# A change to a kernel

A Trainium2 kernel in raw Bass. Each change is traced through the code before it is run; then its result is given, and at the end why.

## The inputs

From the reference program:

~~~python
D_MODEL = 2048
BATCH = 1
SEQ = 256
DEPTH = 1
DEC_BATCH = 8
DEC_SEQ = 4
PAST_LEN = 2048
PAGE_SIZE = 128
LRU_WIDTH = D_MODEL // 2
POOL_WIDTH = D_MODEL - LRU_WIDTH
MIX_WIDTH = LRU_WIDTH + POOL_WIDTH
LRU_HEADS = 8
LRU_HEAD_DIM = LRU_WIDTH // LRU_HEADS
CONV_WIDTH = 4
LRU_C = 8.0
POOL_WINDOWS = (2, 4, 8, 16)
POOL_GROUPS = len(POOL_WINDOWS)
POOL_GROUP_DIM = POOL_WIDTH // POOL_GROUPS
POOL_HIST = max(POOL_WINDOWS) - 1
PEER_HEADS = 8
PEER_NKEYS = 128
PEER_EXPERTS = PEER_NKEYS * PEER_NKEYS
PEER_TOPK = 16
PEER_DKEY = 256
PEER_DHALF = PEER_DKEY // 2
PEER_BLOCK = 128
N_MOD = 6
EPS = 1e-6
kernel_name = 'hymba_rglru_pool_peer_adaln_step'
~~~

The reference program's inputs, by name, type and shape:

~~~text
x_prompt: float32 [1, 256, 2048]
x_sample: float32 [8, 4, 2048]
c_prompt: float32 [1, 2048]
c_sample: float32 [8, 2048]
state_conv: float32 [1, 8, 3, 1024]
state_lru: float32 [1, 8, 1024]
state_pool: float32 [1, 8, 15, 1024]
w_ada: float32 [1, 2048, 12288]
b_ada: float32 [1, 12288]
norm1_g: float32 [1, 2048]
w_in: float32 [1, 2048, 3072]
conv_w: float32 [1, 4, 1024]
conv_b: float32 [1, 1024]
lru_wa: float32 [1, 8, 128, 128]
lru_ba: float32 [1, 8, 128]
lru_wx: float32 [1, 8, 128, 128]
lru_bx: float32 [1, 8, 128]
lru_lambda: float32 [1, 1024]
pool_w: float32 [1, 4, 256, 256]
pool_b: float32 [1, 4, 256]
pool_scale: float32 [1, 1024]
gnorm_lru_g: float32 [1, 1024]
gnorm_pool_g: float32 [1, 1024]
w_out: float32 [1, 2048, 2048]
norm2_g: float32 [1, 2048]
peer_wq: float32 [1, 2048, 2048]
peer_keys: float32 [1, 8, 2, 128, 128]
peer_u: float32 [1, 16384, 2048]
peer_v: float32 [1, 16384, 2048]
final_g: float32 [2048]
~~~

## The kernel

This version passes the check below. Parts that the changes do not touch are left out, as marked.

~~~python
import numpy as np
import concourse.bass as bass
from concourse import mybir
from contextlib import ExitStack, contextmanager
F = mybir.dt.float32
FR = mybir.dt.float32r
I32 = mybir.dt.int32
U32 = mybir.dt.uint32
ALU = mybir.AluOpType
ACT = mybir.ActivationFunctionType
AX = mybir.AxisListType
P = 128
D = 2048
DC = D // P
SEQ = 256
NB, NS = 8, 4
T = SEQ + NB * NS
NC = 1 + NB
CPAD = 32
LC = 8
CW = 4
HIST = 15
WINDOWS = (2, 4, 8, 16)
HEADS, TOPK = 8, 16
# ... lines 25 to 27 left out
CL = CAT + NB * CS
# ... lines 29 to 31 left out
PL = PAT + NB * PS
# ... lines 33 to 35 left out
RAW, SPL = 4, 2
NZ = 24
ORDER = [("ada", m, k) for m in range(5) for k in range(DC)] + [("z", n) for n in range(NZ)]
QORDER = [("a", k) for k in range(DC)] + [("q", n) for n in range(DC)]
_ada = [("ada", m, k) for m in range(2, 6) for k in range(DC)]
FRONT = [("blk", m, b, k) for b in range(4) for m in (1, 0) for k in range(4)]
def _then(n, *units):
    FRONT.extend(units)
    FRONT.extend(_ada[:n])
    del _ada[:n]
_then(3)
_then(2, ("z", 0), ("z", 1))
for _n in range(2, NZ):
    _then(1 + _n % 2 if 2 < _n < 20 else 0, ("z", _n))
_then(2)
_then(2, ("o", 0), ("o", 1))
for _n in range(2, DC):
    _then(2 if _n in (2, 13) else 1 if _n < 13 else 0, ("o", _n))
_then(7)
_then(0, ("q", 0), ("q", 1))
for _n in range(2, DC):
    _then(1 if 3 < _n < 13 else 0, ("q", _n))
M0 = len(FRONT)
_z, _out, _q = ([FRONT.index((k, n)) for n in range(m)] for k, m in (("z", NZ), ("o", DC), ("q", DC)))
SPECIAL = (_z[0], _z[1], _q[0], _q[1])
ZP = NZ + 2 * DC
EG = 8
NG = P // EG
EARLY = (0, 1, 2, 3)
V0 = M0 + P
NU = V0 + P
TCH = 16
NCH = T // TCH
BT = 8
NBT = T // BT
ROUTE_US = 3.7
GATE0_AT = 116
TILES = ((0, 1), (2,), (3,), (4,), (5,), (6,), (7,), ())
POOL_AT = [_z[10], _z[10], _z[10] + 1, _z[11] - 1, _z[11], _z[11], _z[11] + 1, _z[12]]
LRUW_AT = POOL_AT[7] + 1
CONV_AT = [_z[12], _z[12] + 1, _z[13], _z[13] + 1, _z[14] + 1, _z[15], _z[16], _z[16] + 1]
LRU_AT = [max(LRUW_AT + 3 + c, CONV_AT[c] + 2) for c in range(8)]
TAIL_AT = _z[18]
LAST = _z[23]
SCANS_AT = _z[19]
# ... lines 81 to 95 left out
def rank(u):
    return u - sum(1 for v in SPECIAL if v < u) - sum(1 for v in AUX if v < u)
# ... lines 98 to 101 left out
BY_RANK = [u for u in range(NU) if u not in SPECIAL and u not in AUX]
def issue_at(u):
    if u in _z[2:]:
        return _z[_z.index(u) - 2] - 0.5
    return {_out[0]: _z[22] - 0.5, _out[1]: _z[23] - 0.5}.get(u, u)
ISSUES = sorted((u for u in range(NU) if u not in SPECIAL), key=issue_at)
# ... lines 108 to 145 left out
class Chain:
    def __init__(self, eng, sem):
        self.eng, self.sem, self.n, self.base = eng, sem, 0, None
    def done(self, ins):
        ins.then_inc(self.sem, 1)
        self.n += 1
    def wait(self):
        self.eng.wait_ge(self.sem, self.n if self.base is None else self.base + (self.n - self.start))
    def link(self, ins):
        self.done(ins)
        self.wait()
    @contextmanager
    def loop(self, first, end, per):
        count = end - first
        with self.eng.Fori(first, end) as i:
            self.start = self.n
            self.base = i * per + (self.n - first * per)
            yield i
# ... lines 164 to 173 left out
def hybrid_step(nc, w_stream, vecs_d, c_d, hist_d, x_d, lruw_d, poolw_d, keys_d,
                o_y, o_conv, o_lru, o_pool):
    ctx = ExitStack()
    with ctx:
# ... lines 178 to 194 left out
        epsc = sb("epsc", [P, 1])
        rstd = sb("rstd", [P, 2, T])
        soft = sb("soft", [P, 6, LC])
# ... lines 198 to 200 left out
        csil = sb("csil", [P, DC, CPAD])
# ... lines 202 to 204 left out
            mix = sb("mix", [P, MIXN], F, early)
        gates_in = sb("gates_in", [P, 2, NCH, EG * TCH])
        gw_hi = sb("gw_hi", [P, 2, EG, T], FR)
# ... lines 208 to 213 left out
        def bank(b, n=512, at=0):
            return ps[:, b * 512 + at:b * 512 + at + n]
# ... lines 216 to 219 left out
        def carve(n):
            at[0] += n
            assert at[0] <= MIXN
            return at[0] - n
        xc_o, wts_o, _ = carve(2538), carve(2048), carve(22)
        ra_o, ii_o = carve(LC * CL), carve(LC * PL)
        pcat_o, ucat_o, gate_o = carve(LC * PL), carve(LC * CL), carve(LC * T)
        assert ra_o == DC * T
        def view(o, *dims):
            n = int(np.prod(dims))
            v = mix[:, o:o + n]
            if len(dims) == 2:
                return v.rearrange("p (a b) -> p a b", b=dims[1])
            if len(dims) == 3:
                return v.rearrange("p (a b c) -> p a b c", b=dims[1], c=dims[2])
            return v
        pcat, ucat = view(pcat_o, LC, PL), view(ucat_o, LC, CL)
        gate, hist = view(gate_o, LC, T), view(gate_o, NHIST)
        xc_f, sB = view(xc_o, LC, CL), view(xc_o, 6, PL)
        ra_f, dd = view(ra_o, LC, CL), view(ra_o, LC, T)
        ii_f, sA = view(ii_o, LC, CL), view(ii_o, LC, PL)
        xc, ra, ii = xc_f[:, :, 0:XL], ra_f[:, :, 0:XL], ii_f[:, :, 0:XL]
        poolw = view(wts_o, 4, 2, 2 * P)
        lruw = view(wts_o, 2, LC, P)
        tanhs = ucat[:, :, 0:XL]
        y_pool, y_lru = view(pcat_o, LC, T), view(ucat_o, LC, T)
        psq = view(gate_o, LC, T)
        lsq, lsq7 = view(wts_o, LC - 1, T), view(pcat_o + LC * T, 1, T)
        pl_hi, pl_lo = gw_hi[:, 0], gw_hi[:, 1]
        work1 = view(xc_o, DC, T)
        work2 = view(pcat_o, DC, T)
        modrow = view(carve(512), 512)
        own_raw = {_z[0]: view(ra_o, 2048), _z[1]: view(ra_o + 2048, 2048), _q[0]: view(wts_o, 2048), _q[1]: view(gate_o, 2048)}
        x_raw = x[:, :, :].rearrange("p c t -> p (c t)")
        def raw_of(u):
            if u in AUX:
                i = AUX.index(u) % XRAW
                return x_raw[:, 2048 * i:2048 * i + 2048]
            return own_raw[u] if u in SPECIAL else raw[:, slot(u), :]
        hist_conv = view(gate_o, LC, NB, CW - 1)
        hist_pool = view(gate_o + LC * NB * (CW - 1), LC, NB, HIST)
        at[0] = 0
        qT = view(carve(DC * T), DC, T)
        keysT = view(carve(2048), DC, P)
        sc = view(carve(2048), DC, P)
        sc2 = view(carve(2 * P), 2, P)
        eq = view(carve(2 * TOPK * NCAND), 2, TOPK, NCAND)
        topv = view(carve(2 * HEADS * TOPK), HEADS, 2, TOPK)
        topi = view(carve(2 * HEADS * TOPK), HEADS, 2, TOPK)
        topf = view(carve(2 * HEADS * TOPK), HEADS, 2, TOPK)
        cand = view(carve(HEADS * NCAND), HEADS, NCAND)
        cidx = view(carve(HEADS * NCAND), HEADS, NCAND)
        cand2 = view(carve(2 * NCAND), 2, NCAND)
        best = view(carve(P), HEADS, TOPK)
        bpos = view(carve(P), HEADS, TOPK)
        bposf = view(carve(P), HEADS, TOPK)
        eidx = view(carve(P), HEADS, TOPK)
        eint = view(carve(P), P)
        eint2 = view(carve(P), P)
        sel = view(carve(3 * P), 3, P)
        gsum = view(carve(HEADS), HEADS)
        idT = view(carve(3 * T), 3, T)
        assert at[0] <= ROUTEN
        idT_end = at[0]
        loose = keysT[0:NB * NS]
        at[0] = 0
        stage = view(carve(2 * P * TCH), 2, P, TCH)
        one1 = view(carve(4 * 8 * P), 4, 8, P)
        one2 = view(carve(4 * 8 * P), 4, 8, P)
        assert at[0] <= idT_end - 3 * T
        gelq = acc
        gelu_dram = nc.dram_tensor("gelus", (NG, P, EG, T), F, kind="Internal").ap()
        def gel_in(g):
            return gw_lo[:, 1].bitcast(F) if g == 0 else act_hi[:, g % 2 * EG:(g % 2 + 1) * EG, :].bitcast(F)
        raw_in = [sem(f"raw_in{i}") for i in range(RAW)]
        aux_in = [sem(f"aux_in{i}") for i in range(XRAW)]
        own_in = {u: sem(f"own_in{i}") for i, u in enumerate(SPECIAL)}
        hi_ready, lo_ready = sem("hi_ready"), sem("lo_ready")
        fold_ready, xn_ready = sem("fold_ready"), sem("xn_ready")
        pe_hi = sem("pe_hi")
        pe_unit = sem("pe_unit")
        in_vecs, in_c, in_hist, in_x, in_lruw, in_poolw, in_keys = (
            sem(n) for n in ("in_vecs", "in_c", "in_hist", "in_x", "in_lruw", "in_poolw", "in_keys"))
        consts = sem("consts")
        csil_ready = sem("csil_ready")
        sq_ready, stat_ready, std_ready = sem("sq_ready"), sem("stat_ready"), sem("std_ready")
        row_ready = sem("row_ready")
# ... lines 307 to 324 left out
        sel_ready, selT_done, idT_ready = sem("sel_ready"), sem("selT_done"), sem("idT_ready")
        onehots_ready = sem("onehots_ready")
# ... lines 327 to 344 left out
        def wait_raw(eng, u):
            if u in SPECIAL:
# ... lines 347 to 354 left out
        def _(sp):
            def own(u):
                sp.dma_start(own_raw[u], w_stream[row(u)]).then_inc(own_in[u], 16)
            for u in ISSUES:
# ... lines 359 to 362 left out
                    if n >= XRAW:
                        sp.wait_ge(pe_unit, AUX[n - XRAW] + 1)
                    sp.dma_start(raw_of(u), w_stream[row(u)]).then_inc(aux_in[n % XRAW], 16)
                    continue
                if rank(u) >= RAW:
                    old = BY_RANK[rank(u) - RAW]
                    if plain(old):
                        sp.wait_ge(pe_unit, old + 1)
                    else:
                        sp.wait_ge(lo_ready, lows(old))
                if u == 24:
                    own(_z[0])
                    own(_z[1])
                if u == _out[2]:
                    sp.wait_ge(pe_unit, AUX[-1] + 1)
                    sp.dma_start(x[:, :, :], x_d).then_inc(in_x, 16)
                if u == _out[9]:
                    sp.wait_ge(stat_ready, 3)
                    own(_q[0])
                    own(_q[1])
                k = FRONT[u] if u < M0 else ("expert",)
                if k[0] == "blk":
                    r = ORDER.index(("ada", k[1], 4 * k[3]))
                    sp.dma_start(raw[:, slot(u), :].rearrange("p (k n) -> p k n", n=512),
                                 w_stream[r:r + 4, :, 512 * k[2]:512 * k[2] + 512].rearrange("k p n -> p k n")
                                 ).then_inc(raw_in[slot(u)], 16)
                else:
                    sp.dma_start(raw[:, slot(u), :], w_stream[row(u)]).then_inc(raw_in[slot(u)], 16)
            sp.wait_ge(states_saved, 2)
            sp.dma_start(o_conv, o_cv[:, :, :, :]).then_inc(out_sem, 16)
            sp.wait_ge(hl_saved, 2)
            sp.dma_start(o_lru, o_hl[:, :, :]).then_inc(out_sem, 16)
            for q in range(NQ):
                c = slice(q * DC // NQ, (q + 1) * DC // NQ)
                sp.wait_ge(out_ready, q + 1)
                sp.dma_start(o_y[:, c], acc[:, c, :]).then_inc(out_sem, 16)
# ... lines 399 to 401 left out
        def _(pool):
            ch = Chain(pool, pool_steps)
            nc.gpsimd.memset(csil[:, :, NC:], 0.0).then_inc(consts, 1)
            nc.gpsimd.memset(ones[:, :], 1.0).then_inc(consts, 1)
            nc.gpsimd.memset(epsc[:, :], EPS).then_inc(consts, 1)
            nc.gpsimd.iota(iota[:, :], pattern=[[1, P]], base=0, channel_multiplier=0,
                           allow_small_or_imprecise_dtypes=True).then_inc(consts, 1)
            ch.link(nc.gpsimd.memset(ident[:, :], 0.0))
# ... lines 410 to 433 left out
            def pair_indices(i):
# ... lines 435 to 437 left out
                for a, n in PAIRS:
                    o = sum(m for b, m in PAIRS if b < a)
                    nc.gpsimd.tensor_tensor(cidx[0:r, 0:H, o:o + n], topf[0:r, 0:H, 0, a:a + 1].to_broadcast([r, H, n]),
                                            topf[0:r, 0:H, 1, 0:n], ALU.add).then_inc(cidx_ready, 1)
                nc.gpsimd.tensor_tensor(cidx[0:r, 0:H, NCAND - 8:], topf[0:r, 0:H, 0, 8:TOPK],
                                        topf[0:r, 0:H, 1, 0:1].to_broadcast([r, H, 8]), ALU.add).then_inc(cidx_ready, 1)
# ... lines 444 to 446 left out
        def _(dve):
            ch = Chain(dve, dve_steps)
            link = ch.link
            V = nc.vector
            def lo(u):
# ... lines 452 to 457 left out
                V.tensor_tensor(w_lo[:, s, :], raw_of(u), w_hi[:, s, :].bitcast(F), ALU.subtract).then_inc(lo_ready, 1)
            def lo_next(u0, i, per, k, splits=None):
# ... lines 460 to 463 left out
                V.tensor_tensor(w_lo[:, s, :], raw_of(n), w_hi[:, s, :].bitcast(F), ALU.subtract).then_inc(lo_ready, 1)
            def quarter_of(q):
                return slice(q * DC // NQ, (q + 1) * DC // NQ)
            def sample_rows(q, out, scale, shift):
                c, n = quarter_of(q), DC // NQ
                os = out[:, c, SEQ:T].rearrange("p c (b t) -> p c b t", t=NS)
                link(V.tensor_tensor(os, os, scale[:, c, 1:].unsqueeze(3).to_broadcast([P, n, NB, NS]), ALU.mult))
                V.tensor_tensor(os, os, shift[:, c, 1:].unsqueeze(3).to_broadcast([P, n, NB, NS]), ALU.add).then_inc(t_ready, 1)
            def prompt_rows(q, out, scale, shift):
                for c in range(q * DC // NQ, (q + 1) * DC // NQ):
                    ch.done(V.tensor_scalar(out[:, c, 0:SEQ], out[:, c, 0:SEQ], scale[:, c, 0:1], shift[:, c, 0:1],
                                            ALU.mult, ALU.add))
            def rows_low(q, out, first):
# ... lines 477 to 479 left out
                V.tensor_tensor(act_lo[:, c, :], out[:, c, :], act_hi[:, c, :].bitcast(F), ALU.subtract).then_inc(alo_ready, 1)
# ... lines 481 to 486 left out
            link(V.tensor_tensor(work1, x[:, :, :], x[:, :, :], ALU.mult))
# ... lines 488 to 490 left out
            def mod_part(m):
                j = m + 6
                dve.wait_ge(modT_done, j + 1)
                for b in range(4):
                    mt = bank(6 + m % 2).rearrange("p (c b n) -> p b c n", b=4, n=CPAD)[:, b, :, 0:NC]
                    V.tensor_tensor(mod[:, m, 4 * b:4 * b + 4, :], mt, bias[:, m, b, :].unsqueeze(2).to_broadcast([P, 4, NC]),
                                    ALU.add).then_inc(mod_ready, 1)
                if m == 4:
                    dve.wait_ge(mod_ready, rows_made(j + 1))
                    link(V.tensor_scalar(scale2[:, :, :], mod[:, m, :, :], 1.0, None, ALU.add))
                    link(V.tensor_tensor(scale2[:, :, :], scale2[:, :, :], vec("norm2").unsqueeze(2).to_broadcast([P, DC, NC]), ALU.mult))
            def mod_block(j):
# ... lines 503 to 506 left out
                V.tensor_tensor(mod[:, m, c, :], mt, bias[:, m, b, :].unsqueeze(2).to_broadcast([P, 4, NC]),
                                ALU.add).then_inc(mod_ready, 1)
                dve.wait_ge(mod_ready, j + 1)
                if m == 1:
                    link(V.tensor_scalar(scale1[:, c, :], mod[:, m, c, :], 1.0, None, ALU.add))
                    link(V.tensor_tensor(scale1[:, c, :], scale1[:, c, :], vec("norm1")[:, c].unsqueeze(2).to_broadcast([P, 4, NC]),
                                         ALU.mult))
# ... lines 514 to 516 left out
            link(V.tensor_tensor(work2, x[:, :, :], rstd[:, 0, :].unsqueeze(1).to_broadcast([P, DC, T]), ALU.mult))
            for q in range(NQ):
# ... lines 519 to 524 left out
                if q == 2:
                    lo(_z[0])
                    lo(_z[1])
# ... lines 528 to 530 left out
            def pooled(g, s, c0):
# ... lines 532 to 535 left out
                link(V.scalar_tensor_tensor(out=d[:, :, 0:SEQ], in0=s[:, :, HIST:PAT], scalar=1.0 / win,
                                            in1=p[:, :, HIST:PAT], op0=ALU.mult, op1=ALU.subtract))
                ci = vec("cinv")[:, g * HIST:(g + 1) * HIST].unsqueeze(1).to_broadcast([P, 2, HIST])
                link(V.tensor_tensor(fix[:, :, :], s[:, :, HIST:2 * HIST], ci, ALU.mult))
                ch.done(V.tensor_tensor(d[:, :, 0:HIST], fix[:, :, :], p[:, :, HIST:2 * HIST], ALU.subtract))
                for c in range(2):
                    def tail(t):
                        return t[:, c, PAT:PL].rearrange("p (b k) -> p b k", k=PS)[:, :, HIST:]
                    n = V.scalar_tensor_tensor(out=d[:, c, SEQ:T].rearrange("p (b t) -> p b t", t=NS), in0=tail(s),
                                               scalar=1.0 / win, in1=tail(p), op0=ALU.mult, op1=ALU.subtract)
                    if c == 0:
                        ch.done(n)
                n.then_inc(d_ready, 1)
                ch.wait()
# ... lines 550 to 559 left out
            def softplus8():
                dve.wait_ge(soft_a, 1)
                u = soft[:, 1, :]
                link(V.tensor_scalar(soft[:, 3, :], u, 1.0, 1.0, ALU.add, ALU.subtract))
                link(V.tensor_scalar(soft[:, 4, :], soft[:, 3, :], 0.0, None, ALU.is_equal))
                link(V.tensor_tensor(soft[:, 3, :], soft[:, 3, :], soft[:, 4, :], ALU.add))
                link(V.reciprocal(soft[:, 3, :], soft[:, 3, :]))
                link(V.tensor_tensor(soft[:, 3, :], soft[:, 3, :], soft[:, 2, :], ALU.mult))
                link(V.tensor_tensor(soft[:, 3, :], soft[:, 3, :], soft[:, 4, :], ALU.add))
                link(V.tensor_tensor(soft[:, 3, :], soft[:, 3, :], u, ALU.mult))
                link(V.tensor_scalar(soft[:, 4, :], vec("lam"), -1.0, 0.0, ALU.mult, ALU.max))
                link(V.tensor_tensor(soft[:, 3, :], soft[:, 3, :], soft[:, 4, :], ALU.add))
                link(V.tensor_scalar(soft[:, 5, :], soft[:, 3, :], -8.0, None, ALU.mult))
            cw = vec("conv_w").rearrange("p (k c) -> p k c", k=CW)
            def conv(c):
                dve.wait_ge(d_ready, 4)
                wait_evacuated(dve, 8 + 2 * (c // 2 + 1))
                link(V.tensor_scalar(xc[:, c, :], ucat[:, c, CW - 1:CL], cw[:, CW - 1, c:c + 1], vec("conv_b")[:, c:c + 1],
                                     ALU.mult, ALU.add))
                for k in range(CW - 1):
                    n = V.scalar_tensor_tensor(out=xc[:, c, :], in0=ucat[:, c, k:k + XL], scalar=cw[:, k, c:c + 1],
                                               in1=xc[:, c, :], op0=ALU.mult, op1=ALU.add)
# ... lines 582 to 584 left out
            def pool_out(c):
                dve.wait_ge(pool_saved, 16)
                dve.wait_ge(pool_mm, c + 1)
                V.tensor_scalar(y_pool[:, c, :], bank(2 + c % 2, T), vec("pool_b")[:, c:c + 1], vec("pool_s")[:, c:c + 1],
                                ALU.add, ALU.mult).then_inc(ypool_ready, 1)
            def log_a(c):
                dve.wait_ge(sig_ready, c + 1)
                ch.done(V.tensor_scalar(ra[:, c, :], ra[:, c, :], soft[:, 5, c:c + 1], None, ALU.mult))
                ch.done(V.tensor_tensor(ii[:, c, :], ii[:, c, :], xc[:, c, :], ALU.mult))
# ... lines 594 to 598 left out
            at_unit(_z[7] + 2, sums2)
            at_unit(_z[7] + 3, lambda: pooled(0, sA, 0), lambda: double(sB, sA, 0, 2, 6, 2, 3))
            at_unit(_z[8] + 2, lambda: pooled(1, sB, 0), sums8)
            at_unit(_z[8] + 3, sums16)
            at_unit(_z[13] - 1, softplus8)
# ... lines 604 to 607 left out
            def recurrence_input():
                dve.wait_ge(a_ready, 1)
                link(V.tensor_tensor(xc, ra, ra, ALU.mult))
                V.scalar_tensor_tensor(out=xc, in0=xc, scalar=1.0, in1=tanhs, op0=ALU.add, op1=ALU.mult).then_inc(var_ready, 1)
            def times_multiplier():
                dve.wait_ge(mult_ready, 1)
                link(V.memset(xc[:, :, 0:1], 1.0))
                link(V.tensor_tensor(ii, ii, xc, ALU.mult))
                border = CAT - 1
                ch.done(V.memset(by_seq(ra_f, border, CS)[:, :, :, 0], 0.0))
                link(V.tensor_copy(by_seq(ii_f, border, CS)[:, :, :, 0], vec("h0").rearrange("p (c b) -> p c b", b=NB)))
            def scan(c):
                V.tensor_tensor_scan(xc[:, c, :], ra[:, c, :], ii[:, c, :], 0.0, ALU.mult, ALU.add).then_inc(scan_ready, 1)
            def times_gate(c0, c1):
# ... lines 622 to 628 left out
                ch.done(V.tensor_tensor(y[:, :, 0:SEQ], xc[:, c, 0:SEQ], gate[:, c, 0:SEQ], ALU.mult))
                link(V.tensor_tensor(by_seq(y, SEQ, NS), by_seq(h, CAT, CS)[:, :, :, 0:NS], by_seq(gate[:, c], SEQ, NS), ALU.mult))
                V.tensor_tensor(lsq[:, c] if c1 < LC else lsq7, y, y, ALU.mult).then_inc(lsq_ready, 1)
            def pool_norm():
                inv_std(2, rstd[:, 1, :])
                for c in range(LC):
                    n = V.scalar_tensor_tensor(out=y_pool[:, c, :], in0=y_pool[:, c, :], scalar=vec("gn_pool")[:, c:c + 1],
                                               in1=rstd[:, 1, :], op0=ALU.mult, op1=ALU.mult)
                n.then_inc(pnorm_ready, 1)
            def pool_low():
                dve.wait_ge(phi_ready, 1)
                dve.wait_ge(pnorm_ready, 1)
                V.tensor_tensor(pl_lo, y_pool, pl_hi.bitcast(F), ALU.subtract).then_inc(plo_ready, 1)
            def lru_norm():
                def norm(p):
                    for c in (2 * p, 2 * p + 1):
                        n = V.scalar_tensor_tensor(out=y_lru[:, c, :], in0=y_lru[:, c, :], scalar=vec("gn_lru")[:, c:c + 1],
                                                   in1=rstd[:, 0, :], op0=ALU.mult, op1=ALU.mult)
                    n.then_inc(lnorm_ready, 1)
                def low(p):
# ... lines 649 to 651 left out
                    V.tensor_tensor(act_lo[:, c, :], y_lru[:, c, :], act_hi[:, c, :].bitcast(F), ALU.subtract).then_inc(llo_ready, 1)
# ... lines 653 to 658 left out
            def loga_done():
                V.tensor_copy(soft[:, 0, 0:1], soft[:, 5, 0:1]).then_inc(loga_ready, 1)
# ... lines 661 to 667 left out
            at_unit(_z[20] + 2, lambda: times_gate(0, GATE1))
            for c in range(GATE1, LC):
                at_unit(_z[16 + c] + 1, lambda c=c: times_gate(c, c + 1))
            at_unit(LAST + 1, lambda: lo(_out[1]))
            for u in range(2 * DC, _out[0]):
# ... lines 673 to 682 left out
                if not plain(u) and u != _z[0]:
# ... lines 684 to 691 left out
            def residual(c, src, m):
                xs = x[:, c, SEQ:T].rearrange("p (b t) -> p b t", t=NS)
                V.scalar_tensor_tensor(out=x[:, c, 0:SEQ], in0=src[:, 0:SEQ], scalar=mod[:, m, c, 0:1],
                                       in1=x[:, c, 0:SEQ], op0=ALU.mult, op1=ALU.add)
                tmp = rstd[:, 1, 0:NB * NS].rearrange("p (b t) -> p b t", t=NS)
                link(V.tensor_tensor(tmp, src[:, SEQ:T].rearrange("p (b t) -> p b t", t=NS),
                                     mod[:, m, c, 1:].unsqueeze(2).to_broadcast([P, NB, NS]), ALU.mult))
                return V.tensor_tensor(xs, xs, tmp, ALU.add)
            def add_square(c, square):
                link(V.tensor_tensor(square, x[:, c, :], x[:, c, :], ALU.mult))
# ... lines 702 to 718 left out
            lo(_q[1])
            inv_std(4, rstd[:, 0, :])
            for q in range(NQ):
                c = quarter_of(q)
                V.tensor_tensor(work2[:, c, :], x[:, c, :], rstd[:, 0, :].unsqueeze(1).to_broadcast([P, DC // NQ, T]),
                                ALU.mult).then_inc(xn_ready, 1)
# ... lines 725 to 729 left out
            for n in range(DC):
                dve.wait_ge(pe_unit, _q[n] + 1)
                V.tensor_copy(qT[:, n, :], bank(n % 2, T)).then_inc(bank_free[n % 2], 1)
                if n < DC - 1:
                    lo(_q[n + 2] if n < DC - 2 else M0)
            mod_part(5)
            pos50 = iota[:, 0:NCAND]
            def top16(src, tmp, vals, idx):
                link(V.max(vals[:, 0:8], src))
                ch.done(V.max_index(idx[:, 0:8], vals[:, 0:8], src))
                link(V.match_replace(tmp, vals[:, 0:8], src, -3.0e38))
                link(V.max(vals[:, 8:16], tmp))
                ch.done(V.max_index(idx[:, 8:16], vals[:, 8:16], tmp))
            now = [0]
            def route(i):
# ... lines 745 to 750 left out
                for n in range(2 * H):
                    h, p = n // 2, n % 2
                    top16(sc[0:r, n, :], sc2[0:r, n % 2, :], topv[0:r, h, p, :], topi[0:r, h, p, :].bitcast(U32))
                    yield 1.6
                ch.wait()
                V.tensor_scalar(topf[0:r, 0:H, 0, :], topi[0:r, 0:H, 0, :].bitcast(U32), float(P), None, ALU.mult).then_inc(lists_ready, 1)
                made["lists", i] = now[0]
                V.tensor_copy(topf[0:r, 0:H, 1, :], topi[0:r, 0:H, 1, :].bitcast(U32)).then_inc(lists_ready, 1)
                yield 0.9
                o = 0
                for a, n in PAIRS:
                    ch.done(V.tensor_tensor(cand[0:r, 0:H, o:o + n], topv[0:r, 0:H, 0, a:a + 1].to_broadcast([r, H, n]),
                                            topv[0:r, 0:H, 1, 0:n], ALU.add))
                    o += n
                link(V.tensor_tensor(cand[0:r, 0:H, o:], topv[0:r, 0:H, 0, 8:TOPK], topv[0:r, 0:H, 1, 0:1].to_broadcast([r, H, 8]), ALU.add))
                yield 2.4
                for h in range(H):
                    top16(cand[0:r, h, :], cand2[0:r, h % 2, :], best[0:r, h, :], bpos[0:r, h, :].bitcast(U32))
                    yield 1.4
                ch.wait()
                link(V.tensor_copy(bposf[0:r, 0:H], bpos[0:r, 0:H].bitcast(U32)))
                dve.wait_ge(cidx_ready, i * 9 + 9)
                for h in range(0, H, 2):
                    link(V.tensor_tensor(eq[0:r], pos50[0:r].unsqueeze(1).unsqueeze(1).to_broadcast([r, 2, TOPK, NCAND]),
                                         bposf[0:r, h:h + 2, :].unsqueeze(3).to_broadcast([r, 2, TOPK, NCAND]), ALU.is_equal))
                    link(V.tensor_tensor(eq[0:r], eq[0:r], cidx[0:r, h:h + 2, :].unsqueeze(2).to_broadcast([r, 2, TOPK, NCAND]), ALU.mult))
                    yield 3.7
                    link(V.reduce_sum(eidx[0:r, h:h + 2, :], eq[0:r], axis=AX.X))
                    yield 1.9
                link(V.tensor_copy(gsum[0:r, 0:H], best[0:r, 0:H, 0]))
                V.tensor_tensor(best[0:r, 0:H], best[0:r, 0:H], gsum[0:r, 0:H].unsqueeze(2).to_broadcast([r, H, TOPK]), ALU.subtract).then_inc(dif_ready, 1)
# ... lines 782 to 785 left out
                ch.done(V.tensor_scalar(e2, e1, 7, None, ALU.logical_shift_right))
                link(V.tensor_scalar(e1, e1, P - 1, None, ALU.bitwise_and))
                at_least(dve, selT_done, i)
                V.tensor_copy(sel[0:r, 0, 0:k], e2).then_inc(cidx_used, 1)
                ch.done(V.tensor_copy(sel[0:r, 1, 0:k], e1))
                yield 1.5
            def until(unit):
                while now[0] < unit:
                    yield None
            def gates_of(i):
                r, H = tile_shape(i)
                dve.wait_ge(exp_ready, i + 1)
                link(V.reduce_sum(gsum[0:r, 0:H], best[0:r, 0:H], axis=AX.X))
                link(V.reciprocal(gsum[0:r, 0:H], gsum[0:r, 0:H]))
                V.tensor_tensor(sel[0:r, 2, 0:H * TOPK].rearrange("p (h k) -> p h k", k=TOPK), best[0:r, 0:H],
                                gsum[0:r, 0:H].unsqueeze(2).to_broadcast([r, H, TOPK]), ALU.mult).then_inc(sel_ready, 1)
                made["sel", i] = now[0]
            def choice_out(i):
                r = P if i < TT - 1 else T - (TT - 1) * P
                dve.wait_ge(selT_done, i + 1)
                V.tensor_copy(idT[:, :, i * P:i * P + r], bank(2 + i % 2, 3 * r).rearrange("p (j t) -> p j t", j=3)).then_inc(idT_ready, 1)
            wide = iota[:, :].unsqueeze(1).to_broadcast([P, BT, P])
            def onehots(i):
                s = i % 4
                def col(j):
                    return idT[:, j, BT * i:BT * i + BT].unsqueeze(2).to_broadcast([P, BT, P])
                at_least(dve, gmm, 2 * (i - 3))
                ch.done(V.tensor_tensor(one1[:, s], wide, col(0), ALU.is_equal))
                link(V.tensor_tensor(one2[:, s], wide, col(1), ALU.is_equal))
                V.tensor_tensor(one2[:, s], one2[:, s], col(2), ALU.mult).then_inc(onehots_ready, 1)
                made["ones", i] = now[0]
            def choose():
                for i in range(TT):
                    if i:
                        yield from until(made["lists", i - 1] + 2)
                    yield from route(i)
                    yield from until(made["dif", i] + 2)
                    gates_of(i)
                    yield 0.8
                for i in range(TT):
                    yield from until(made["sel", i] + (2 if i < TT - 1 else 3))
                    choice_out(i)
                    yield 0.6
                dve.wait_ge(idT_ready, TT)
                for i in range(NBT):
                    if i:
                        yield from until(made["ones", i - 1] + 1)
                    onehots(i)
                    yield 3.7
            def gated(tile, g, k, par, turn):
                if k == 0:
                    dve.wait_ge(gate_in[par], turn)
                    dve.wait_ge(gelu_in[par], turn)
                src = gel_in(g)
                at_least(dve, gw_ready, tile - 1)
                V.tensor_tensor(prod[:, k % 2, :].rearrange("p (c t) -> p c t", t=TCH), src[:, k, :].rearrange("p (c t) -> p c t", t=TCH),
                                gates_in[:, par, :, k * TCH:(k + 1) * TCH], ALU.mult).then_inc(prod_done, 1)
            def gated_low(tile, k, par):
                dve.wait_ge(gwhi_ready, tile + 1)
                V.tensor_tensor(gw_lo[:, par, k, :], prod[:, k % 2, :], gw_hi[:, par, k, :].bitcast(F),
                                ALU.subtract).then_inc(gw_ready, 1)
            steps, left = choose(), 0.0
            for n in range(P):
                now[0] = n
                lo(M0 + n + 1)
                if GATE0_AT <= n < GATE0_AT + EG:
                    k = n - GATE0_AT
# ... lines 853 to 906 left out
            for q in range(NQ):
# ... lines 908 to 910 left out
                V.tensor_tensor(acc[:, c, :], acc[:, c, :], rstd[:, 0, :].unsqueeze(1).to_broadcast([P, n, T]),
                                ALU.mult).then_inc(out_ready, 1)
        @block.scalar
        def _(act):
            ch = Chain(act, act_steps)
            act.dma_start(c_ap := view(gate_o + NHIST, DC, NC), c_d).then_inc(in_c, 16)
# ... lines 917 to 920 left out
            def hi(u):
                if plain(u):
                    return
                s, old = place(u) % SPL, split_before(u)
                wait_raw(act, u)
                if old is not None:
                    act.wait_ge(pe_hi, place(old) + 1)
                    low_made(old)
                nc.scalar.activation(w_hi[:, s, :], raw_of(u), ACT.Copy).then_inc(hi_ready, 1)
            def hi_next(u0, i, per, k, splits=None):
                n, moved = u0 + k + 1, i * (splits or per)
                low_made(split_before(n), moved)
                act.wait_ge(raw_in[slot(n)], i * (per // RAW * 16) + (turn(n) * 16 + 16))
                act.wait_ge(pe_hi, moved + (place(n) + 1 - SPL))
                nc.scalar.activation(w_hi[:, place(n) % SPL, :], raw_of(n), ACT.Copy).then_inc(hi_ready, 1)
            def stats(n, out, width, bank_no):
                act.wait_ge(stat_ready, n)
                nc.scalar.activation(out, bank(bank_no, T), ACT.Sqrt, bias=epsc[:, :], scale=1.0 / width).then_inc(std_ready, 1)
            act.wait_ge(in_c, 16)
            nc.scalar.activation(csil[:, :, 0:NC], c_ap, ACT.Silu).then_inc(csil_ready, 1)
            def rows(j):
                at_least(act, modT_done, j)
                nc.scalar.activation(modrow, bank(4 + j % 2), ACT.Copy).then_inc(row_ready, 1)
            def block_rows(j):
                act.wait_ge(pe_unit, 4 * j + 4)
                rows(j)
            def part_rows(m):
                act.wait_ge(pe_unit, FRONT.index(("ada", m, DC - 1)) + 1)
                rows(m + 6)
            def high_quarter(q, first):
                c = slice(q * DC // NQ, (q + 1) * DC // NQ)
                act.wait_ge(t_ready, first + q + 1)
                nc.scalar.activation(act_hi[:, c, :], work2[:, c, :], ACT.Copy).then_inc(ahi_ready, 1)
            block_rows(0)
            block_rows(1)
            stats(1, rstd[:, 0, :], D, 2)
# ... lines 957 to 964 left out
            hi(_z[0])
            hi(_z[1])
# ... lines 967 to 969 left out
            def soft_exponents():
                act.wait_ge(in_vecs, 16)
                ch.link(nc.scalar.activation(soft[:, 0, :], vec("lam"), ACT.Abs))
                ch.link(nc.scalar.activation(soft[:, 1, :], soft[:, 0, :], ACT.Exp, scale=-1.0))
                nc.scalar.activation(soft[:, 2, :], soft[:, 1, :], ACT.Ln, bias=1.0).then_inc(soft_a, 1)
# ... lines 975 to 977 left out
            def lru_gate(c):
                act.wait_ge(lru_mm, c + 1)
                ch.done(nc.scalar.activation(ra[:, c, :], bank(2, XL), ACT.Sigmoid, bias=vec("ba")[:, c:c + 1]))
# ... lines 981 to 991 left out
            def multiplier():
                act.wait_ge(var_ready, 1)
                nc.scalar.activation(xc, xc, ACT.Sqrt).then_inc(mult_ready, 1)
# ... lines 995 to 1017 left out
            at_unit(_z[20] + 1, gate_gelu)
            at_unit(_z[3], soft_exponents)
            for u in range(2 * DC, _out[0]):
                if not plain(u) and u != _z[0]:
                    hi(next_split(u))
                if u == LAST + 1:
                    hi(_out[1])
                if u == _z[7]:
                    act.dma_start(poolw, poolw_d).then_inc(in_poolw, 16)
                kind = FRONT[u - 1]
                if kind[0] == "z" and kind[1] >= 16:
                    n = kind[1]
                    act.wait_ge(pe_unit, u)
                    if n == 16:
                        act.wait_ge(hist_ready, 2 + 2 * LC)
                    nc.scalar.activation(gate[:, n - 16, :], bank(n % 2, T), ACT.Copy if n < 16 + GATE1 else ACT.Gelu_apprx_tanh
                                         ).then_inc(bank_free[n % 2], 1)
                k = FRONT[u]
                if k[0] == "ada" and k[2] == DC - 1:
                    part_rows(k[1])
                for f in extra.get(u, []):
                    f()
            stats(3, rstd[:, 0, :], D // 2, 2)
            for p in range(LC // 2):
                lru_high(p)
            for n in range(2, DC):
                hi(_out[n])
            part_rows(4)
            hi(_q[0])
            hi(_q[1])
            stats(4, rstd[:, 0, :], D, 2)
            for q in range(NQ):
                act.wait_ge(xn_ready, q + 1)
                for c in range(q * DC // NQ, (q + 1) * DC // NQ):
                    ch.done(nc.scalar.activation(work2[:, c, 0:SEQ], work2[:, c, 0:SEQ], ACT.Identity,
                                                 scale=scale2[:, c, 0:1], bias=mod[:, 3, c, 0:1]))
                ch.wait()
                high_quarter(q, T2)
            hi(_q[2])
            act.wait_ge(alo_ready, L3)
            act.dma_start(keysT, keys_d).then_inc(in_keys, 16)
            for n in range(3, DC):
                hi(_q[n])
# ... lines 1061 to 1159 left out
                            load_gelus(i * 2 + 3, gel_in(1), 1)
                        else:
                            load_gates(i * 2 + 4, 0)
                            load_gelus(i * 2 + 4, gel_in(2), 0)
                    v_group(lambda k: hi_next(v_unit(g), i, 2 * EG, k), i * (2 * EG) + (g + 1) * EG, load, j)
            g = NG - 3
            v_group(lambda k: hi(v_unit(g) + k + 1), (g + 1) * EG, load_next(g + 2, 1), 0)
            g = NG - 2
            v_group(lambda k: hi(v_unit(g) + k + 1), (g + 1) * EG, lambda: None, 1)
            def scaled(k):
                for c in (2 * k, 2 * k + 1):
                    act.wait_ge(xnew_ready, c + 1)
                    nc.scalar.activation(acc[:, c, :], x[:, c, :], ACT.Copy, scale=vec("final")[:, c:c + 1]).then_inc(xg_ready, 1)
            for k in range(EG - 1):
                hi(v_unit(NG - 1) + k + 1)
                if k:
                    scaled(k - 1)
            scaled(EG - 2)
            scaled(EG - 1)
            stats(5, rstd[:, 0, :], D, 6)
        @block.tensor
        def _(pe):
            mm = nc.tensor.matmul
            def project(u, slot, b, quarters=None, moved=0):
                s = slot % SPL
                pe.wait_ge(hi_ready, moved + (place(u) + 1))
                for c in range(DC):
                    w = slice(c * P, (c + 1) * P)
                    if quarters is not None and c % (DC // NQ) == 0:
                        pe.wait_ge(alo_ready, quarters + c // (DC // NQ) + 1)
                    mm(bank(b, T), w_hi[:, s, w], act_hi[:, c, :], start=c == 0, stop=False)
                    n = mm(bank(b, T), w_hi[:, s, w], act_lo[:, c, :], start=False, stop=False)
                n.then_inc(pe_hi, 1)
                pe.wait_ge(lo_ready, moved + lows(u))
                for c in range(DC):
                    w = slice(c * P, (c + 1) * P)
                    n = mm(bank(b, T), w_lo[:, s, w], act_hi[:, c, :], start=False, stop=c == DC - 1)
                n.then_inc(pe_unit, 1)
            def sums(n, src, b):
                pe.wait_ge(sq_ready, n)
                mm(bank(b, T), ones[:, :], src, start=True, stop=True).then_inc(stat_ready, 1)
            def pool_sums():
                pe.wait_ge(psq_ready, 1)
                pe.wait_ge(mod_ready, 8)
                for c in range(LC):
                    i = mm(bank(7, T), ones[:, :], psq[:, c, :], start=c == 0, stop=c == LC - 1)
                i.then_inc(stat_ready, 1)
            def lru_sums(c0, c1):
                for c in range(c0, c1):
                    pe.wait_ge(lsq_ready, max(c - GATE1 + 2, 1))
                    i = mm(bank(2, T), ones[:, :], lsq[:, c, :] if c < LC - 1 else lsq7[:, 0, :], start=c == 0, stop=c == LC - 1)
# ... lines 1211 to 1214 left out
            def ada_unit(u, m, k):
# ... lines 1216 to 1218 left out
                for b in range(4):
                    n = mm(bank(4 + m % 2)[CPAD * b:CPAD * (b + 1), :], csil[:, k, :], raw_of(u)[:, b * 512:(b + 1) * 512],
# ... lines 1221 to 1231 left out
            def block_unit(u, j, k):
# ... lines 1233 to 1235 left out
                for q in range(4):
                    n = mm(bank(4 + j % 2)[CPAD * q:CPAD * (q + 1), :], csil[:, 4 * k + q, :], raw[:, slot(u), q * 512:(q + 1) * 512],
                           start=k == 0, stop=k == 3)
                n.then_inc(pe_unit, 1)
            def fold_rows(j):
                pe.wait_ge(row_ready, j + 1)
                at_least(pe, mod_ready, rows_made(max(j - 1, 0)))
                for c in range(4):
                    n = mm(bank(6 + j % 2, CPAD, c * CPAD), modrow[:, c * P:(c + 1) * P], fold[:, :], start=True, stop=True)
                n.then_inc(modT_done, 1)
            def part(u, b, chunks, first, last, high, low, ready):
                s = place(u) % SPL
                pe.wait_ge(hi_ready, place(u) + 1)
                for c in chunks:
                    w = slice(c * P, (c + 1) * P)
                    ready(c)
                    mm(bank(b, T), w_hi[:, s, w], high(c), start=first and c == chunks[0], stop=False)
                    n = mm(bank(b, T), w_hi[:, s, w], low(c), start=False, stop=False)
# ... lines 1254 to 1256 left out
                for c in chunks:
                    w = slice(c * P, (c + 1) * P)
                    n = mm(bank(b, T), w_lo[:, s, w], high(c), start=False, stop=last and c == chunks[-1])
# ... lines 1260 to 1268 left out
            for u in range(2 * DC):
# ... lines 1270 to 1274 left out
                if 25 <= u < 31:
                    quarter_part(_z[u % 2 ^ 1], u % 2 ^ 1, (u - 25) // 2, 0)
            def pool_mm_of(c):
# ... lines 1278 to 1282 left out
                for h in range(2):
                    n = mm(bank(2 + c % 2, T), poolw[:, g, h, j * P:(j + 1) * P], dd[:, 2 * g + h, :], start=h == 0, stop=h == 1)
                n.then_inc(pool_mm, 1)
            def lru_mm_of(c):
# ... lines 1287 to 1291 left out
                mm(bank(2, XL), lruw[:, 0, c, :], xc[:, c, :], start=True, stop=True)
                mm(bank(3, XL), lruw[:, 1, c, :], xc[:, c, :], start=True, stop=True).then_inc(lru_mm, 1)
# ... lines 1294 to 1331 left out
            for u in range(_out[1] + 1, _q[0]):
# ... lines 1333 to 1341 left out
                if u == _q[0] - 5:
# ... lines 1343 to 1345 left out
            for q in range(NQ):
                for n in range(2):
                    quarter_part(_q[n], n, q, L2)
            for u in range(_q[2], M0):
# ... lines 1350 to 1356 left out
                if u == _q[14]:
# ... lines 1358 to 1360 left out
            def scores(t):
# ... lines 1362 to 1365 left out
                for j in range(DC):
                    n = mm(bank(4 + j // 4, P, j % 4 * P)[0:r, :], qT[:, j, t * P:t * P + r], keysT[:, j, :], start=True, stop=True)
                n.then_inc(score_mm, 1)
            def transposes(t):
                r = P if t < TT - 1 else T - (TT - 1) * P
                if t < TT - 1:
                    pe.wait_ge(sel_ready, t + 1)
                else:
                    pe.wait_ge(unpacked, 64)
                rows = sel if t < TT - 1 else loose
                at_least(pe, idT_ready, t - 1)
                for j in range(3):
                    n = nc.tensor.transpose(bank(2 + t % 2, r, j * r), rows[0:r, j, :], ident[0:r, 0:r])
                n.then_inc(selT_done, 1)
            scores(0)
            def dense_gates(i):
                pe.wait_ge(onehots_ready, i + 1)
                for q in range(2):
                    b = 2 * (i % 2) + q
                    at_least(pe, gcopied, 2 * i + q - 3)
                    for t in range(4):
                        n = mm(bank(4 + b, P, t * P), one1[:, i % 4, 4 * q + t, :], one2[:, i % 4, 4 * q + t, :],
                               start=True, stop=True)
                    n.then_inc(gmm, 1)
            for n in range(P):
                pe.wait_ge(bank_free[n % 2], (ZP + n) // 2)
                project(M0 + n, M0 + n, n % 2)
                if n == 1:
                    scores(1)
                if n == made["lists", 0] + 2:
                    scores(2)
                for i in range(TT):
                    if n == made["sel", i] + (1 if i < TT - 1 else 2):
                        transposes(i)
                for i in range(NBT):
                    if n == made["ones", i] + 1:
                        dense_gates(i)
            def second_product(unit, tiles, par, uses):
                pe.wait_ge(gw_ready, tiles + EG)
                for k in range(EG):
                    s = k % SPL
                    pe.wait_ge(hi_ready, unit + (k + 1 + NSPLIT - M0))
                    for h in range(2):
                        b = (2 * k + h) % 4
                        at_least(pe, vbank_free[b], uses + (2 * k + h) // 4)
                        for e in range(EG):
                            w = slice(e * 2 * P + h * P, e * 2 * P + (h + 1) * P)
                            mm(bank(2 + b, T), w_hi[:, s, w], gw_hi[:, par, e, :], start=e == 0, stop=False)
                            n = mm(bank(2 + b, T), w_hi[:, s, w], gw_lo[:, par, e, :], start=False, stop=False)
                    n.then_inc(pe_hi, 1)
                    pe.wait_ge(lo_ready, unit + (k + 1 + NSPLIT - M0))
                    for h in range(2):
                        b = (2 * k + h) % 4
                        for e in range(EG):
                            w = slice(e * 2 * P + h * P, e * 2 * P + (h + 1) * P)
                            n = mm(bank(2 + b, T), w_lo[:, s, w], gw_hi[:, par, e, :], start=False, stop=e == EG - 1)
# ... lines 1422 to 1430 left out
def kernel(**inputs):
# ... lines 1432 to 1445 left out
    parts = [np.stack([ada[k[1], k[2]] if k[0] == "ada" else z[k[1]] for k in ORDER]),
             proj(a["w_out"][0], list(range(DC))), np.stack([q[n] if kind == "q" else ada[5, n] for kind, n in QORDER])]
    parts += [u[g] for g in EARLY] + [v[0], v[1], v[2]]
    for g in range(len(EARLY), NG):
        parts += [u[g], v[g - 1]]
    w_stream = np.concatenate(parts + [v[NG - 1]])
# ... lines 1452 to 1486 left out
~~~

## The check

Each version is built for the chip and then run in the instruction-level simulator with its race detector on. The run must end, and the outputs must be finite and agree with the reference within bounds. A version can fail by a data race, a semaphore race, a deadlock, NaN or inf, wrong values, a read of memory that it has not written, or a refusal by the build. The simulator fills memory that was never written with NaN and refuses most reads of bytes that still belong to an earlier tile.

## Change 1, to the kernel above

~~~diff
--- before.py
+++ after.py
@@ -51,13 +51,14 @@
 _then(2, ("o", 0), ("o", 1))
 for _n in range(2, DC):
     _then(2 if _n in (2, 13) else 1 if _n < 13 else 0, ("o", _n))
-_then(7)
+_then(11)
 _then(0, ("q", 0), ("q", 1))
 for _n in range(2, DC):
     _then(1 if 3 < _n < 13 else 0, ("q", _n))
 M0 = len(FRONT)
 _z, _out, _q = ([FRONT.index((k, n)) for n in range(m)] for k, m in (("z", NZ), ("o", DC), ("q", DC)))
-SPECIAL = (_z[0], _z[1], _q[0], _q[1])
+OWN = (_q[0] - 7, _q[0] - 6, _q[0] - 5, _q[0] - 4)
+SPECIAL = (_z[0], _z[1], _q[0], _q[1]) + OWN
 ZP = NZ + 2 * DC
 EG = 8
 NG = P // EG
@@ -249,7 +250,9 @@
         work1 = view(xc_o, DC, T)
         work2 = view(pcat_o, DC, T)
         modrow = view(carve(512), 512)
-        own_raw = {_z[0]: view(ra_o, 2048), _z[1]: view(ra_o + 2048, 2048), _q[0]: view(wts_o, 2048), _q[1]: view(gate_o, 2048)}
+        own_raw = {_z[0]: view(ra_o, 2048), _z[1]: view(ra_o + 2048, 2048), _q[0]: view(wts_o, 2048), _q[1]: view(gate_o, 2048),
+                   OWN[0]: view(ra_o, 2048), OWN[1]: view(ra_o + 2048, 2048), OWN[2]: view(ra_o + 4096, 2048),
+                   OWN[3]: view(xc_o + T, 2048)}
         x_raw = x[:, :, :].rearrange("p c t -> p (c t)")
         def raw_of(u):
             if u in AUX:
@@ -378,6 +381,8 @@
                     sp.dma_start(x[:, :, :], x_d).then_inc(in_x, 16)
                 if u == _out[9]:
                     sp.wait_ge(stat_ready, 3)
+                    for v in OWN:
+                        own(v)
                     own(_q[0])
                     own(_q[1])
                 k = FRONT[u] if u < M0 else ("expert",)
~~~

### Trace

1. The hunks:
   - `_then(7)` becomes `_then(11)`: four more ada units sit ahead of q0, so `_q[0]` moves.
   - `OWN` names units `_q[0]-7` to `_q[0]-4`. `SPECIAL` grows from 4 to 8, which touches `rank`, `BY_RANK`, `ISSUES` and `own_in`.
   - `own_raw` gains three blocks from `ra_o` and one at `xc_o + T`.
   - SP issues four more DMAs at `_out[9]`, after `stat_ready` 3.

2. Does the ada count still come out? `_ada` has 4*16 = 64 entries. Consumption is 3+2+26 (n=3..19) = 31, then +2+2 = 35, then +14 in the o loop = 49. The old 7 gave 56, and q4..q11 took the last 8. The new 11 gives 60, and q4..q7 take the last 4; later slices are empty. M0 is unchanged. `("ada", 5, 15)` now follows q7 instead of q11. `part_rows` uses `FRONT.index`, so its wait follows the move.

3. Which units are OWN? The tail is o14, o15, then 11 ada units at `_q[0]-11` to `_q[0]-1`, with indices 49..59, all m=5. OWN holds indices 53..56. The x reload at `_out[2]` waits for `AUX[-1] + 1`, so AUX lies earlier and does not contain OWN.

4. Does the raw ring still match? `rank` subtracts SPECIAL, so units after OWN lose four ranks, exactly RAW = 4. `BY_RANK` and `ISSUES` drop the same units. `old = BY_RANK[rank(u) - RAW]` therefore names the true previous ring user. `slot` and `turn` are left out, but `slot` is used by SP and readers alike. Closed on the printed side.

5. Who writes and reads OWN bytes? `own(u)` writes `own_raw[u]` and adds 16 to a dedicated semaphore in `own_in`. `raw_of(u)` returns the same view, and `ada_unit` reads `raw_of(u)`. `wait_raw` has a SPECIAL branch, but the first lines of `ada_unit` are left out, so its call cannot be read. One semaphore per DMA satisfies the Trainium skill's DMA rule that only the full 16 means landed.

6. Where do the blocks lie? xc_o = 0, wts_o = 2538, ra_o = 4608. PL = 423 and CL = 315, so ii_o = 7128, pcat_o = 10512, ucat_o = 13896, gate_o = 16416. OWN[0] is 4608..6656, OWN[1] 6656..8704, OWN[2] 8704..10752, OWN[3] 288..2336. `_q[0]` raw is 2538..4586 and `_q[1]` raw 16416..18464: no overlap among them. OWN[2] runs 240 elements into `y_pool[:, 0]` and `work2[:, 0]`.

7. Is `y_pool` still read when OWN[2] lands? At `_out[9]` SP has first waited for `lo_ready` of ring unit `_out[7]`, four ranks back. The DVE reaches that low half after `pool_low`, and `pool_low` waited for `phi_ready`, the high-half read. Those reads precede the DMA.

8. Are ra and ii dead? Their late readers are `tensor_tensor_scan` calls; `times_gate` follows and raises `lsq_ready`. `lru_sums` waits for it before statistic 3. SP waits `stat_ready` 3 ahead of `own(v)`. Closed for those.

9. Is xc dead for OWN[3]? The scan and `times_gate` reads close the same way. The copy behind `hl_saved` may also read xc; its lines are left out. Residual squares are also hidden. The `+ T` offset leaves the first row of `work1` untouched, but the `square` operand cannot be read.

10. Could `work2` overwrite OWN[2] before PE reads it? DVE writes `work2` after `inv_std(4)`, fed by `stats(4)`, which waits `stat_ready` 4. If that matmul follows unit `_q[0]-5`, the order holds: the Trainium skill's TensorE page says matmuls complete in program order. The body of `if u == _q[0] - 5:` comes at the end of the unit's iteration, after the unit itself, and the remaining hidden lines there precede the q parts. No printed line puts the sum earlier.

11. Later users: `keysT` at 4608 loads after `alo_ready` L3, downstream of `work2`. `qT` at 0 is written after `pe_unit` reaches `_q[0] + 1`, so OWN[3] was consumed.

12. Could SP block? The `stat_ready` 3 wait already stood at this point, and the four DMAs add no wait. PE needs no OWN data to reach statistic 3.

13. Weighing: no printed line yields a fault. The riskiest access is OWN[3] over xc, with OWN[2] into `work2` next; `sp.wait_ge(stat_ready, 3)` closes the visible readers of xc. A race through the hidden state copy or the squares is the remaining danger. The forecast is a pass.

Verdict before the run: it passes the check (chance of passing: 69 in 100).

### Result

The version failed with a data race.

~~~text
RaceCondition: Single-core race (core 0)
WRITE(mix) without proper synchronization with prior op READ(gw_hi) which is PE instruction #1870, but this WRITE is only synchronized with PE instructions through #1869. The current op is SDMA packets on HWDGE queue of SP (qSPDynamicHW) engines 0,1,2,3,4,5,6,7,8,9,10,11,12,13,14,15 (#109 on engine 0).
Prior Instruction I-7703 :  PE Matmult wait:S[hi_ready]>=32 out=[dt.float32@ps_set+512:[[4096, 128], [1, 288]]] in=[dt.float32r@gw_hi_set:[[4608, 128], [1, 288]], dt.float32r@w_hi_set+3072:[[4096, 128], [1, 128]]] start_tensor_calc=True stop_tensor_calc=False tile_size=(128, 128) tile_position=(0, 0) 
Current Instruction I-265 :  SP DMACopy wait:S[stat_ready]>=3 out=[dt.float32@mix_set+4608:[[19234, 128], [1, 2048]]] in=[dt.float32@in_w_stream_dram_set+32768000:[[2048, 128], [1, 2048]]] queue=qSPDynamicHW mode=Copy oob_is_err=True cce_op=AluOpType.bypass single_packet=False ant_dge_precooked=True  update:S[own_in4]+=16
~~~

## Trying a fix

The refused write is SP's `own(OWN[0])`: `own_in4` is the fifth `SPECIAL` unit, and mix+4608 is `ra_o`. The prior read is a PE matmul on `gw_hi`, offset 0, which is `pl_hi`. `hi_ready>=32` likely means place 31, o7; w_hi+3072 is slot 1, chunk 8, the pooled half. `gates_in` holds 2*18*128 = 4608 floats, so `gw_hi` likely lies over mix 4608..9216, which `assert ra_o == DC * T` supports. `OWN[0]`, `OWN[1]` and the first 512 elements of `OWN[2]` therefore cover `pl_hi` and `pl_lo`, which the output projection reads through o15. The added loop at `_out[9]` waits only for `stat_ready` 3. A repair must put these writes after o15, yet before PE needs unit `_q[0] - 7`. Issuing at `_q[0] - 3` fits and keeps the blocks; moving them needs other space whose late readers are hidden.

~~~diff
--- before.py
+++ after.py
@@ -382,8 +382,10 @@
                 if u == _out[9]:
                     sp.wait_ge(stat_ready, 3)
+                    own(_q[0])
+                    own(_q[1])
+                if u == _q[0] - 3:
+                    sp.wait_ge(pe_unit, _out[-1] + 1)
                     for v in OWN:
                         own(v)
-                    own(_q[0])
-                    own(_q[1])
                 k = FRONT[u] if u < M0 else ("expert",)
                 if k[0] == "blk":
~~~

`pe_unit` at `_out[-1] + 1` orders all four writes after every pooled-half read. The ring wait at `_q[0] - 3` already asks for unit `_q[0] - 11`, which follows o15, and units up to `_q[0] - 8` are issued by then, so no cycle of waits appears. The danger left is hidden: residual squares under `OWN[3]`, or a statistic 4 taken before `OWN[2]` is read, which would free `work2` too soon. A pass is more likely than not. Chance of passing: 71 in 100.

The patched version passed the check.

The message and the pass bear out the cause: the first chunk of `gw_hi` shares bytes with `OWN[0]`. The exact range, mix 4608..9216, still rests on left-out lines, the body of `sb` and the stack that releases `mix`; the patched version was not run on a chip. The patch cures the fault and gives up the early start. "waits only for `stat_ready` 3" is too narrow: the ring wait had also covered `lo_ready` of `_out[7]`. `OWN[3]` lies outside `gw_hi`, so its delay is not shown to be needed; the added `pe_unit` wait repeats the ring's order.

## Why change 1 failed

The rule comes from the code and the message: a DMA may overwrite bytes only when it is ordered, directly or through other engines, after the last reader of what they hold, under whichever name it reads them. Before the change the views of `_z[0]` and `_z[1]` over these bytes were loaded at unit 24, ahead of the pool half's split, and `_q[0]` and `_q[1]` lay outside them.

A chip would meet the race too: on the Trainium skill's architecture page the engines run in parallel and synchronise only through semaphores, and later output units would likely multiply weights instead of activations.

The trace in hindsight. Step 8 is true of the names it checked, but it left the deciding gap. It asked whether "ra and ii" were dead, found their last readers in the scans, which `times_gate` follows, and closed on `stat_ready` 3. The trace took it that only names carved from `mix` use those bytes, and no step visited `pl_hi` and `pl_lo` as later occupants.

The indentation and `early` argument of `mix`, followed by the sizes of the tensors allocated after it, pointed there.

Step 7 had found the ring wait, `lo_ready` of `_out[7]`, but asked only what it does for `y_pool`. That wait leaves the matmuls of `_out[7]` and later free to be still to come.

Step 13 is the false one: it rested on "the visible readers of xc", and the hidden state copy and the squares were not "the remaining danger". The counts in steps 2, 3 and 6 hold. The danger it named for OWN[3] did not show: the patched version keeps that view and passes, though with the load issued later.

To carry over. When a DMA is given a "dead" region of a buffer released from an early stack, compute which later allocations occupy those bytes, and check that the DMA is ordered after every use of them, under old names and new, that comes before it in the kernel, and that each later writer is ordered after the DMA's data has been read.
